# A change to a kernel

A Trainium2 kernel in raw Bass. Each change is traced through the code before it is run; then its result is given, and at the end why.

## The inputs

From the reference program:

~~~python
D_MODEL = 2048
BATCH = 1
SEQ = 256
DEPTH = 1
DEC_BATCH = 1
DEC_SEQ = 1024
PAST_LEN = 512
GRID_W = 64
NA_HEADS = 16
HEAD_DIM = 64
NA_WIDTH = NA_HEADS * HEAD_DIM
POOL_WINDOWS = (2, 4, 8, 16)
N_POOL = len(POOL_WINDOWS)
POOL_WIDTH = D_MODEL // 2
POOL_GROUP = POOL_WIDTH // N_POOL
MIX_WIDTH = NA_WIDTH + POOL_WIDTH
IN_WIDTH = 3 * NA_WIDTH + POOL_WIDTH
NA_MAX_ROWS = 8
NA_COLS = 16
Q_BLOCK_ROWS_MAX = 8
Q_BLOCK_COLS = 16
CTX_Q_BLOCK = 128
N_EXPERTS = 16
EC_CAPACITY_FACTOR = 2
D_EXPERT = 1024
N_MOD = 6
RMS_EPS = 1e-6
NEG_INF = -1e30
kernel_name = "hybrid_na_pool_ec_diffusion_step"
_drawn_inputs = setup_inputs
def setup_inputs(seed: int = 0) -> dict:
    key = jax.random.key(seed)
    ks = jax.random.split(key, 20)
    nrm = lambda k, shape, s: jax.random.normal(k, shape, jnp.float32) * s
    return {
        'x_prompt': nrm(ks[0], (BATCH, SEQ, D_MODEL), 1.0),
        'x_sample': nrm(ks[1], (DEC_BATCH, DEC_SEQ, D_MODEL), 1.0),
        'cache_k': nrm(ks[2], (DEC_BATCH, DEPTH, PAST_LEN, NA_HEADS, HEAD_DIM), 1.0),
        'cache_v': nrm(ks[3], (DEC_BATCH, DEPTH, PAST_LEN, NA_HEADS, HEAD_DIM), 1.0),
        'c': nrm(ks[4], (DEC_BATCH, D_MODEL), 1.0),
        'c_ctx': nrm(ks[5], (D_MODEL,), 1.0),
        'w_mod': nrm(ks[6], (DEPTH, D_MODEL, N_MOD * D_MODEL), D_MODEL ** -0.5),
        'b_mod': nrm(ks[7], (DEPTH, N_MOD * D_MODEL), 0.02),
        'norm_mix': 1.0 + nrm(ks[8], (DEPTH, D_MODEL), 0.02),
        'norm_ffn': 1.0 + nrm(ks[9], (DEPTH, D_MODEL), 0.02),
        'w_in': nrm(ks[10], (DEPTH, D_MODEL, IN_WIDTH), D_MODEL ** -0.5),
        'rpb': nrm(ks[11], (DEPTH, NA_HEADS, 2 * NA_MAX_ROWS - 1, 2 * NA_COLS - 1), 0.1),
        'w_pool': nrm(ks[12], (DEPTH, N_POOL, POOL_GROUP, POOL_GROUP), POOL_GROUP ** -0.5),
        'pool_scale': 1.0 + nrm(ks[13], (DEPTH, POOL_WIDTH), 0.1),
        'w_out': nrm(ks[14], (DEPTH, MIX_WIDTH, D_MODEL), MIX_WIDTH ** -0.5),
        'w_router': nrm(ks[15], (DEPTH, D_MODEL, N_EXPERTS), D_MODEL ** -0.5),
        'w_gate': nrm(ks[16], (DEPTH, N_EXPERTS, D_MODEL, D_EXPERT), D_MODEL ** -0.5),
        'w_up': nrm(ks[17], (DEPTH, N_EXPERTS, D_MODEL, D_EXPERT), D_MODEL ** -0.5),
        'w_down': nrm(ks[18], (DEPTH, N_EXPERTS, D_EXPERT, D_MODEL), D_EXPERT ** -0.5),
        'norm_final': 1.0 + nrm(ks[19], (D_MODEL,), 0.02),
    }
def setup_inputs(seed=0):
    import zlib
    import numpy as np
    out = dict(_drawn_inputs(seed))
    spreads = {}
    factors = {'norm_mix': 2.837,
     'rpb': 8.0,
     'norm_final': 8.427,
     'cache_k': 8.0,
     'cache_v': 8.0,
     'norm_ffn': 4.887}
    for name, (base, spread) in spreads.items():
        noise = np.random.default_rng([zlib.crc32(name.encode()), seed]).standard_normal(out[name].shape)
        drawn = base * np.exp(spread * noise) if base else spread * noise
        out[name] = __import__('jax').numpy.asarray(drawn.astype(out[name].dtype))
    for name, factor in factors.items():
        out[name] = (out[name] * factor).astype(out[name].dtype)
    return out
~~~

## The kernel

This version passes the check below. Parts that the changes do not touch are left out, as marked.

~~~python
from contextlib import ExitStack
import numpy as np
import concourse.bass as bass
from concourse import mybir
ACT = mybir.ActivationFunctionType
ALU = mybir.AluOpType
AX = mybir.AxisListType
F32 = mybir.dt.float32
F32R = mybir.dt.float32r
U32 = mybir.dt.uint32
ds = bass.ds
P = 128
D = 2048
KD = D // P
LAT, CTX = 1024, 256
TOK = LAT + CTX
PAST = 512
H, DH = 16, 64
NA_W = H * DH
IN_W = 4096
MIX_W = 2048
GRID_W, ROWS = 64, 16
WIN_R, WIN_C = 8, 16
QR, QC = 8, 16
KR, KC = 12, 32
NKL = KR * KC
NKEY = NKL + PAST
# ... lines 28 to 31 left out
CAP = CAP_L + CAP_C
# ... lines 33 to 36 left out
TPG = GT // P
CH = 4096
CW = CH // KD
AHEAD = 1
FIRST = 16
COLB = (0, 8, 24, 32)
KIND = (0, 1, 1, 2)
BOFF = (16, 8, 0)
def block_diffusion_step(nc, xcat, condT, bmodT, normmT, normfT, nfin, poolsT, w_mod, w_in, wpool,
                         w_out, wrT, w_gate, w_up, w_down, kcT, vcache, biasE, masks, invcnt, identity,
                         y_prompt, y_sample, new_k, new_v):
    projT = nc.dram_tensor("projT", [IN_W, TOK], F32, kind="Internal").ap()
    mixhi_d = nc.dram_tensor("mixhi", [MIX_W, TOK], F32, kind="Internal").ap()
    mixlo_d = nc.dram_tensor("mixlo", [MIX_W, TOK], F32, kind="Internal").ap()
# ... lines 51 to 53 left out
    with ExitStack() as top:
        def sem(name):
            return top.enter_context(nc.semaphore(name))
        def sb(name, shape, dt=F32):
            return top.enter_context(nc.sbuf_tensor(name, shape, dt))
        ps = top.enter_context(nc.psum_tensor("ps", [P, 8, 512], F32))
        ident = sb("ident", [P, P])
# ... lines 61 to 83 left out
def mod_first(nc, sem, v):
    ps, ident, modT, bmod, cT, nmT, mulT, addT = (v[n] for n in
# ... lines 86 to 94 left out
    with nc.sbuf_tensor("m_raw", [P, 2, CH], F32) as raw, nc.sbuf_tensor("m_row", [2, 2, CW], F32) as row, \
            nc.Block() as block:
        @block.sync
        def _(sp):
# ... lines 99 to 110 left out
        def _(act):
# ... lines 112 to 114 left out
        def _(pe):
# ... lines 116 to 130 left out
        def _(dve):
# ... lines 132 to 147 left out
def input_projection(nc, sem, v):
    ps, ident, modT, bmod, cT, mulT, addT = (v[n] for n in ("ps", "ident", "modT", "bmod", "cT", "mulT", "addT"))
# ... lines 150 to 172 left out
    with ExitStack() as ctx:
        def sb(name, shape, dt=F32):
            return ctx.enter_context(nc.sbuf_tensor(name, shape, dt))
# ... lines 176 to 193 left out
        def _(sp):
# ... lines 195 to 219 left out
        def _(pool):
# ... lines 221 to 231 left out
        def _(act):
            def square(g, t):
# ... lines 234 to 236 left out
                nc.scalar.activation(ps[:, 4:8, :].rearrange("p b n -> p (b n)"), xt[:, t % 2, :], ACT.Square,
                                     accum_out=stat[:, t % 2, 0:1]).then_inc(x_square, 1)
                act.wait_ge(x_rms, g * (3 * TPG) + 3 * t + 1)
                nc.scalar.activation(stat[:, t % 2, 1:2], stat[:, t % 2, 0:1], ACT.Sqrt).then_inc(x_rms, 1)
            def make_hi(g, n, s):
                act.wait_ge(w_loaded[s], g * (8 * NCH) + (n - s) * 8 + 16)
                for q in range(NP):
                    act.wait_ge(piece_used, g * (NCH * NP) + n * NP + (q + 1))
                    nc.scalar.activation(piece(whi, s, q), piece(raw, s, q), ACT.Copy).then_inc(w_hi_made, 1)
# ... lines 246 to 259 left out
        def _(dve):
            for n, (what, credit) in enumerate(((piece_used, SLOTS), (w_lo_made, SLOTS), (sums_read, 4),
                                                (mod_read, 1))):
                nc.vector.memset(tmp[:, 0, 64 * n:64 * n + 64], 0.0).then_inc(what, credit)
            dve.wait_ge(mod_read, 1)
            def scale_tile(g, t):
                st = stat[:, t % 2, :]
                at = g * (3 * TPG) + 3 * t
                dve.wait_ge(x_square, g * TPG + t + 1)
                nc.vector.tensor_scalar(st[:, 0:1], st[:, 0:1], 1.0 / D, EPS, ALU.mult, ALU.add).then_inc(x_rms, 1)
                dve.wait_ge(x_rms, at + 2)
                nc.vector.reciprocal(st[:, 0:1], st[:, 1:2]).then_inc(x_rms, 1)
                dve.wait_ge(x_rms, at + 3)
                nc.vector.tensor_scalar(xt[:, t % 2, :], xt[:, t % 2, :], st[:, 0:1], None, ALU.mult
                                        ).then_inc(x_scaled, 1)
            def modulate_tile(g, t):
                c = g if t >= 3 else 0
                def multiply_add(b):
# ... lines 278 to 286 left out
                    nc.vector.tensor_tensor(t3, t3, a, ALU.add).then_inc(h_step, 1)
                multiply_add(0)
                for b in range(4):
# ... lines 290 to 292 left out
                    nc.vector.tensor_tensor(hlo[:, 4 * b:4 * b + 4, t * P:t * P + P],
                                            tmp[:, b % 2, :].rearrange("p (k n) -> p k n", k=4),
                                            hhi[:, 4 * b:4 * b + 4, t * P:t * P + P].bitcast(F32),
                                            ALU.subtract).then_inc(h_made, 1)
            def make_lo(g, n, s):
                for q in range(NP):
                    dve.wait_ge(w_hi_made, g * (NCH * NP) + n * NP + (q + 1))
                    nc.vector.tensor_tensor(piece(wlo, s, q), piece(raw, s, q), piece(whi, s, q).bitcast(F32),
                                            ALU.subtract).then_inc(w_lo_made, 1)
# ... lines 302 to 307 left out
            def mod_sums(g, n):
                dve.wait_ge(mod_in, g * (NCH * 16) + n * 16 + 16)
                dve.wait_ge(mod_turned, g * NCH + n + AHEAD)
                for k in range(KD):
                    for c in range(2):
                        w = modraw[:, k * CW:(k + 1) * CW]
                        if k == 0:
                            ins = nc.vector.tensor_scalar(acc[:, c, :], w, cT[:, k, c:c + 1], None, ALU.mult)
                        else:
                            dve.wait_ge(mod_step, g * (2 * KD * NCH) + n * (2 * KD) + 2 * (k - 1) + c + 1 + AHEAD)
                            ins = nc.vector.scalar_tensor_tensor(out=acc[:, c, :], in0=w,
                                                                 scalar=cT[:, k, c:c + 1], in1=acc[:, c, :],
                                                                 op0=ALU.mult, op1=ALU.add)
                        ins.then_inc(mod_step, 1)
            def chunk(g, n, s, following=True):
# ... lines 323 to 327 left out
                dve.wait_ge(mod_turned, g * NCH + n + 1 + AHEAD)
                at = g * (2 * NCH) + n * 2 + MB0
                nc.vector.tensor_tensor(modT[:, ds(at, 2), :], ps[:, 4, 0:4].rearrange("p (b c) -> p b c", c=2),
                                        bmod[:, ds(at, 2), :], ALU.add).then_inc(mod_read, 1)
# ... lines 332 to 344 left out
        def _(pe):
            with pe.Fori(0, 2) as g:
                for t in range(TPG):
                    pe.wait_ge(x_scaled, g * TPG + t + 1)
                    for b in range(4):
# ... lines 350 to 353 left out
                        for k in range(4):
                            kk = 4 * b + k
                            last = nc.tensor.transpose(ps[:, b, k * P:k * P + P],
                                                       xt[:, t % 2, kk * P:kk * P + P], ident[:])
                        last.then_inc(x_turned, 1)
                with pe.Fori(0, NCH // 2) as i:
                    pe.wait_ge(h_made, g * (4 * TPG) + 4 * TPG)
                    for s in range(2):
# ... lines 362 to 377 left out
                        pe.wait_ge(mod_step, g * (2 * KD * NCH) + i * (4 * KD) + (s + 1) * 2 * KD + AHEAD)
# ... lines 379 to 383 left out
                                                        start=True, stop=True)
                        last.then_inc(mod_turned, 1)
def attention(nc, sem, v):
    ps, ident, projT = v["ps"], v["ident"], v["projT"]
    J = H // 2
    W = 10
    LW = 8
    U = 2 * W
# ... lines 392 to 397 stand in the diff
    q_hi_made = sem("a_q_hi_made")
    k_hi_made = sem("a_k_hi_made")
    q_lo_made = sem("a_q_lo_made")
    k_lo_made = sem("a_k_lo_made")
    vc_in = [sem(f"a_vc_in{h}") for h in range(2)]
    v_in = sem("a_v_in")
    v_laid = sem("a_v_laid")
    kx_in = sem("a_kx_in")
    bias_in = [sem(f"a_bias_in{h}") for h in range(2)]
# ... lines 407 to 426 stand in the diff
    pool_step = sem("a_pool_step")
    mean_stored = sem("a_mean_stored")
# ... lines 429 to 441 stand in the diff
        mask = sb("mask", [P, 6, NKL])
        brow = sb("brow", [P, 2, 16 * 48])
        bias = sb("bias", [P, 2, 6, NKL])
        vc = sb("vc", [P, PAST // P, P])
        qraw = sb("qraw", [P, TOK])
        kraw = sb("kraw", [P, KCOL])
        q8 = sb("q8", [P, TOK])
        qst = sb("qst", [P, 2, TOK], F32R)
# ... lines 450 to 463 stand in the diff
        inv = sb("inv", [P, TOK])
# ... lines 465 to 474 stand in the diff
                sp.wait_ge(q_lo_made, j * 2 + h)
                sp.wait_ge(k_lo_made, j * 2 + h)
                for half in range(2):
                    f = slice(half * DH, half * DH + DH)
                    sp.dma_start(qraw[f, :], projT[ds(j * P + h * DH, DH), :]).then_inc(kq_in, 16)
                    sp.dma_start(kraw[f, 0:TOK], projT[ds(j * P + (NA_W + h * DH), DH), :]).then_inc(kq_in, 16)
                    sp.dma_start(kraw[f, TOK:KCOL], v["kcT"][ds(j * P + h * DH, DH), :]).then_inc(kq_in, 16)
            def load_cached_values(j, h):
# ... lines 483 to 494 stand in the diff
            for h in range(2):
                sp.dma_start(brow[:, h, :], v["biasE"][h]).then_inc(bias_in[h], 16)
            for h in range(2):
                load_cached_values(0, h)
            sp.dma_start(kx[:], rows(1, 0, LAT, CTX)).then_inc(kx_in, 16)
# ... lines 500 to 529 stand in the diff
            pool.dma_start(pd[:, 0:KD], v["normmT"]).then_inc(mean_stored, 16)
            nc.gpsimd.memset(pu[:], 0.0).then_inc(pool_step, 1)
            def make_lo(j, h):
                pool.wait_ge(k_hi_made, j * 2 + (h + 1))
                nc.gpsimd.tensor_tensor(kll[:, h, :], kraw[:], khh[:, h, :].bitcast(F32), ALU.subtract
                                        ).then_inc(k_lo_made, 1)
# ... lines 536 to 542 stand in the diff
                        a0 = 4 * (1 - rb)
                        nc.gpsimd.tensor_tensor(
                            bias[:, h, 3 * rb + kind, :].rearrange("p (r c) -> p r c", c=KC),
                            b3[:, a0:a0 + KR, BOFF[kind]:BOFF[kind] + KC],
                            mask[:, 3 * rb + kind, :].rearrange("p (r c) -> p r c", c=KC), ALU.add
                        ).then_inc(bias_made, 1)
            make_lo(0, 0)
            pool.wait_ge(mask_in, 16)
# ... lines 551 to 553 left out
            for w in range(len(POOLW)):
                PER = w + 5
                pool.wait_ge(mean_stored, w * 32 + FIRST)
                pool.dma_start(inv[:], v["invcnt"][w:w + 1, :].broadcast_to([P, TOK])).then_inc(u_in, 16)
                base_u = w * (16 + 64) + 16
                with pool.Fori(0, 2) as i:
# ... lines 560 to 562 left out
                    for dst, src, n in SEG:
                        pool.dma_start(pu[:, dst:dst + n],
                                       projT[ds(i * P + (3 * NA_W + 2 * w * P), P), src:src + n]).then_inc(u_in, 16)
                    pool.wait_ge(u_in, i * 32 + (base_u + 32))
                    src = pu[:]
                    lo, hi = 0, PW
                    for m in range(w + 1):
                        a, b = (1, 0) if m == 0 else (1 << (m - 1), 1 << (m - 1))
                        lo, hi = lo + a, hi - b
                        dst = pc[:, m % 2, :]
                        if m:
                            pool.wait_ge(pool_step, i * PER + (steps + m))
                        nc.gpsimd.tensor_tensor(dst[:, lo:hi], src[:, lo - a:hi - a], src[:, lo + b:hi + b], ALU.add
                                                ).then_inc(pool_step, 1)
                        src = dst
                    pool.wait_ge(pool_step, i * PER + (steps + w + 1))
                    other = pc[:, (w + 1) % 2, :]
                    for s0, d0, ln in SEG:
                        nc.gpsimd.tensor_tensor(other[:, s0:s0 + ln], src[:, s0:s0 + ln], inv[:, d0:d0 + ln],
                                                ALU.mult).then_inc(pool_step, 1)
                    pool.wait_ge(pool_step, i * PER + (steps + w + 3))
                    for s0, d0, ln in SEG:
                        nc.gpsimd.tensor_tensor(pd[:, d0:d0 + ln], other[:, s0:s0 + ln], pu[:, s0:s0 + ln],
                                                ALU.subtract).then_inc(pool_step, 1)
                    pool.wait_ge(pool_step, i * PER + (steps + w + 5))
                    pool.dma_start(v["mean_d"][ds(i * P + 2 * w * P, P), :], pd[:]).then_inc(mean_stored, 16)
# ... lines 589 to 594 left out
        def _(act):
            def scale_q(j, h):
                act.wait_ge(kq_in, j * 192 + (96 * h + 96))
                act.wait_ge(q_lo_made, j * 2 + h)
                nc.scalar.activation(q8[:, 0:LAT].rearrange("p (b r c) -> p b r c", b=4, c=QC),
                                     qraw[:, 0:LAT].rearrange("p (r b c) -> p b r c", b=4, c=QC), ACT.Copy,
                                     scale=float(DH) ** -0.5).then_inc(q_scaled, 1)
                nc.scalar.activation(q8[:, LAT:TOK], qraw[:, LAT:TOK], ACT.Copy, scale=float(DH) ** -0.5
                                     ).then_inc(q_scaled, 1)
            def q_high(j, h, units):
                act.wait_ge(scored, units)
# ... lines 606 to 630 stand in the diff
                    nc.scalar.activation(V[:, n, :, :], ps[:, 7, :].rearrange("p (r f) -> p r f", r=4), ACT.Copy
# ... lines 632 to 653 stand in the diff
                        q_high(j, 1, j * U + 1)
                    if u == 11:
# ... lines 656 to 727 stand in the diff
                nc.vector.tensor_copy(khh[:, h, :], kraw[:]).then_inc(k_hi_made, 1)
            def q_low(j, h):
                dve.wait_ge(q_hi_made, j * 2 + (h + 1))
                nc.vector.tensor_tensor(qst[DH:P, h, :], q8[DH:P, :], qst[DH:P, h, :].bitcast(F32), ALU.subtract
# ... lines 732 to 794 stand in the diff
            def values(j, u):
                h, latent, b = unit(u)
                f = slice(h * DH, h * DH + DH)
# ... lines 798 to 827 stand in the diff
            for n in range(NB):
                batch(0, n, True)
            for u in range(3):
                scores(0, u)
            turn(0, 0)
            with pe.Fori(0, J) as j:
# ... lines 834 to 843 stand in the diff
    NCH = D // CW
    NP = 4
    SLOTS = 2 * NP
    NG = len(POOLW)
    THIRDS = ((0, 512), (512, 512), (1024, 256))
    pool_consts = sem("o_pool_consts")
    mean_in = [sem(f"o_mean_in{s}") for s in range(2)]
# ... lines 851 to 867 left out
    with nc.sbuf_tensor("gate_row", [P, 2, D], F32) as gate_row:
        with ExitStack() as ctx:
            def sb(name, shape, dt=F32):
                return ctx.enter_context(nc.sbuf_tensor(name, shape, dt))
            wp = sb("wp", [P, 8, 256])
            psc = sb("psc", [P, 8])
            mean = sb("mean", [P, 2, 2, TOK])
            pl = sb("pl", [P, 2, TOK])
            plhi = sb("plhi", [P, 2, TOK], F32R)
            pllo = sb("pllo", [P, 2, TOK], F32R)
            block = ctx.enter_context(nc.Block())
            @block.sync
            def _(sp):
# ... lines 881 to 887 left out
                for g in range(NG):
                    for b in range(2):
# ... lines 890 to 894 left out
                        sp.dma_start(mixhi_d[r:r + P, :], plhi[:, n % 2].bitcast(F32)).then_inc(pooled_stored[n % 2], 16)
                        sp.dma_start(mixlo_d[r:r + P, :], pllo[:, n % 2].bitcast(F32)).then_inc(pooled_stored[n % 2], 16)
# ... lines 897 to 899 left out
            def _(pe):
                for c in range(2):
                    for b in range(4):
                        if c:
                            pe.wait_ge(gate_read, b + 1)
                        for k in range(4):
                            col = modT[:, 32 + 4 * b + k, c:c + 1].broadcast_to([P, P])
                            last = nc.tensor.matmul(ps[:, b, k * P:k * P + P], col, ident[:], start=True, stop=True)
# ... lines 908 to 923 left out
            def _(act):
# ... lines 925 to 932 left out
            def _(dve):
# ... lines 934 to 938 left out
                for n in range(8):
                    for t, (t0, tn) in enumerate(THIRDS):
# ... lines 941 to 943 left out
                        nc.vector.tensor_scalar(pl[:, n % 2, t0:t0 + tn], ps[:, t, 0:tn], psc[:, n:n + 1], None,
                                                ALU.mult).then_inc(pooled_scaled, 1)
# ... lines 946 to 950 left out
        with ExitStack() as ctx:
            def sb(name, shape, dt=F32):
                return ctx.enter_context(nc.sbuf_tensor(name, shape, dt))
# ... lines 954 to 967 left out
            def _(sp):
# ... lines 969 to 971 left out
                sp.sem_inc(y_ready, AHEAD)
# ... lines 973 to 985 left out
            def _(pool):
                def store_y(g, n, s):
                    pool.wait_ge(y_ready, g * (NCH * TPG) + n * TPG + TPG + AHEAD)
# ... lines 989 to 1005 left out
            def _(act):
                with act.Fori(0, 2) as g:
                    with act.Fori(0, NCH // 2) as i:
                        for s in range(2):
                            act.wait_ge(w_loaded[s], g * (NCH * 8) + i * 16 + 16)
                            for q in range(NP):
# ... lines 1012 to 1015 left out
                                nc.scalar.activation(whi[:, s, q * QP:(q + 1) * QP], raw[:, s, q * QP:(q + 1) * QP],
                                                     ACT.Copy).then_inc(w_hi_made, 1)
            @block.vector
            def _(dve):
# ... lines 1020 to 1029 left out
                def add_tile(g, n, t, s):
                    at = g * (NCH * TPG) + n * TPG + t
# ... lines 1032 to 1058 left out
            def _(pe):
# ... lines 1060 to 1077 left out
def router(nc, sem, v):
    ps, ident, modT, nfT, mulT, addT = (v[n] for n in ("ps", "ident", "modT", "nfT", "mulT", "addT"))
# ... lines 1080 to 1101 left out
    with ExitStack() as ctx:
        def sb(name, shape, dt=F32):
            return ctx.enter_context(nc.sbuf_tensor(name, shape, dt))
# ... lines 1105 to 1126 left out
        def _(sp):
# ... lines 1128 to 1134 left out
        def _(pool):
# ... lines 1136 to 1141 left out
        def _(act):
# ... lines 1143 to 1163 left out
        def _(pe):
# ... lines 1165 to 1205 left out
        def _(dve):
# ... lines 1207 to 1215 left out
            def scale_tile(t):
                st = stat[:, t % 2, :]
# ... lines 1218 to 1276 left out
def experts(nc, sem, v):
    ps, ident, modT, mulT, addT = (v[n] for n in ("ps", "ident", "modT", "mulT", "addT"))
# ... lines 1279 to 1312 left out
    with ExitStack() as ctx:
        def sb(name, shape, dt=F32):
            return ctx.enter_context(nc.sbuf_tensor(name, shape, dt))
# ... lines 1316 to 1344 left out
        def _(sp):
# ... lines 1346 to 1358 left out
        def _(pool):
# ... lines 1360 to 1394 left out
        def _(act):
# ... lines 1396 to 1447 left out
        def _(dve):
# ... lines 1449 to 1459 left out
            def build_xs(n, groups):
                for r in groups:
                    k0, k1 = GROUPS[r]
                    nk = k1 - k0
                    turned = ps[:, r % 3, 0:nk * CAP].rearrange("p (k n) -> p k n", k=nk)
# ... lines 1465 to 1498 left out
            def h_low(e, j, b):
                dve.wait_ge(h_hi, e * KF + 2 * j + b + 1)
                hi, full = h[:, 2 * j + b, 0:CAP].bitcast(F32), hf[:, b, :]
# ... lines 1502 to 1559 left out
        def _(pe):
# ... lines 1561 to 1568 left out
            def turn_xs(n, groups, banks_free):
                pe.wait_ge(gathered, n * 32 + 32)
                for r in groups:
# ... lines 1572 to 1576 left out
                    for k in range(k0, k1):
                        at = (k - k0) * CAP
                        nc.tensor.transpose(ps[:, r % 3, at:at + CAP_L], xg_l[:, k * P:k * P + P], ident[:])
                    for k in range(k0, k1):
                        at = (k - k0) * CAP
# ... lines 1582 to 1584 left out
            def expert(e, last_expert=False):
                for c in range(NCH):
                    s = c % 2
                    done = e * EP + c * NP + SLOTS
                    if c < NUP:
# ... lines 1590 to 1593 left out
                        for b in range(2):
# ... lines 1595 to 1597 left out
                            for k in range(KD):
                                if k % 8 == 0:
                                    pe.wait_ge(w_lo_made, done + 2 * b + k // 8 + 1)
                                at = k * CW + b * P
# ... lines 1602 to 1634 left out
def final_norm(nc, sem, v):
# ... lines 1636 to 1644 left out
    with ExitStack() as ctx:
        def sb(name, shape, dt=F32):
            return ctx.enter_context(nc.sbuf_tensor(name, shape, dt))
# ... lines 1648 to 1654 left out
        def _(sp):
# ... lines 1656 to 1662 left out
        def _(pool):
            for t in range(NT):
                pool.wait_ge(y_made, t + 1)
                rows = v["y_sample"][t * P:t * P + P, :] if t * P < LAT else v["y_prompt"][t * P - LAT:t * P - LAT + P, :]
# ... lines 1667 to 1670 left out
        def _(act):
# ... lines 1672 to 1680 left out
        def _(dve):
            dve.wait_ge(gain_in, 16)
            for t in range(NT):
                st = stat[:, t % 2, :]
# ... lines 1685 to 1699 left out
    for rb in range(2):
# ... lines 1701 to 1710 left out
    rows = []
# ... lines 1712 to 1764 left out
~~~

## The check

Each version is built for the chip and then run in the instruction-level simulator with its race detector on. The run must end, and the outputs must be finite and agree with the reference within bounds. A version can fail by a data race, a semaphore race, a deadlock, NaN or inf, wrong values, a read of memory that it has not written, or a refusal by the build. The simulator fills memory that was never written with NaN and refuses most reads of bytes that still belong to an earlier tile.

## Change 1, to the kernel above

~~~diff
--- before.py
+++ after.py
@@ -392,6 +392,7 @@
     CB = CTX // P
     KCOL = TOK + PAST
     NB = 5
+    OWN = 512 - NKL
     mask_in = sem("a_mask_in")
     kq_in = sem("a_kq_in")
     q_scaled = sem("a_q_scaled")
@@ -407,20 +408,20 @@
     bias_made = sem("a_bias_made")
     scored = sem("a_scored")
     maxed = sem("a_maxed")
+    biased = sem("a_biased")
     negmax_ready = sem("a_negmax_ready")
     exped = sem("a_exped")
-    summed = sem("a_summed")
     inverted = sem("a_inverted")
-    probs_ready = sem("a_probs_ready")
     turned = sem("a_turned")
-    copied_a = sem("a_copied_a")
-    copied_b = sem("a_copied_b")
+    copied = sem("a_copied")
     valued = sem("a_valued")
+    out_scaled = sem("a_out_scaled")
+    out_turned = sem("a_out_turned")
     out_hi = sem("a_out_hi")
     out_lo = sem("a_out_lo")
     batch_turned = sem("a_batch_turned")
     batch_read = sem("a_batch_read")
-    att_stored = [sem(f"a_att_stored{h}") for h in range(2)]
+    att_stored = sem("a_att_stored")
     newk_stored = sem("a_newk_stored")
     newv_stored = sem("a_newv_stored")
     u_in = sem("a_u_in")
@@ -429,13 +430,12 @@
     PADL = 8
     SEG = ((PADL, 0, LAT), (PADL + LAT + 2 * PADL, LAT, CTX))
     PW = LAT + CTX + 4 * PADL
+    ORDER = [(True, 0), (True, 1), (True, 2), (True, 3), (False, 0), (True, 4), (True, 5), (True, 6), (True, 7), (False, 1)]
     def unit(u):
         h, w = divmod(u % U, W)
-        return (h, True, w) if w < LW else (h, False, w - LW)
+        return (h, *ORDER[w])
     def lat_before(u):
-        return LW * (u // W) + min(u % W, LW)
-    def maxed_before(u):
-        return u + lat_before(u)
+        return LW * (u // W) + sum(latent for latent, _ in ORDER[:u % W])
     with ExitStack() as ctx:
         def sb(name, shape, dt=F32):
             return ctx.enter_context(nc.sbuf_tensor(name, shape, dt))
@@ -450,14 +450,14 @@
         khh = sb("khh", [P, 2, KCOL], F32R)
         kll = sb("kll", [P, 2, KCOL], F32R)
         vT = sb("vT", [P, TOK])
-        vL = sb("vL", [P, 4 * 512 + CTX])
+        vL = sb("vL", [P, 4, KC * ROWS])
         kx = sb("kx", [P, CTX])
         V = sb("V", [P, 4, 4, P])
         Vx = sb("Vx", [P, CB, P])
         Kx = sb("Kx", [P, CB, P])
-        T = sb("T", [P, 2, NKL])
         pr = sb("pr", [P, 4, NKEY])
         prT = sb("prT", [P, 2, NKEY])
+        pairs = sb("a_pairs", [P, W, P])
         athi = sb("athi", [P, TOK], F32R)
         atlo = sb("atlo", [P, TOK], F32R)
         st = sb("a_st", [P, 4, 8])
@@ -465,10 +465,22 @@
         pu = sb("pu", [P, PW])
         pc = sb("pc", [P, 2, PW])
         pd = sb("pd", [P, TOK])
-        BATCH_AT = {12 + 2 * n: n for n in range(4)}
+        BATCH_AT = {12: 0, 14: 1, 17: 2, 19: 3}
         block = ctx.enter_context(nc.Block())
         def rows(section, j, first=0, n=TOK):
             return projT[ds(j * P + section * NA_W, P), first:first + n]
+        def scores_of(u):
+            return ps[:, 2 * (u % 2):2 * (u % 2) + 2, :].rearrange("p b n -> p (b n)")
+        def turned_pair(w):
+            return ps[:, 6, P + (w % 2) * P:2 * P + (w % 2) * P]
+        def tokens_of(t, w):
+            latent, b = ORDER[w]
+            if not latent:
+                return t[:, LAT + b * P:LAT + b * P + P]
+            cb, rb = b // 2, b % 2
+            return t[:, 0:LAT].rearrange("p (r c) -> p r c", c=GRID_W)[:, rb * QR:rb * QR + QR, cb * QC:cb * QC + QC]
+        def as_tokens(t, w):
+            return t.rearrange("p (r c) -> p r c", c=QC) if ORDER[w][0] else t
         @block.sync
         def _(sp):
             def load_head(j, h):
@@ -483,12 +495,9 @@
                 sp.dma_start(vc[:, :, h * DH:h * DH + DH],
                              v["vcache"][:, ds(j * P + h * DH, DH)].rearrange("(b p) f -> p b f", p=P)
                              ).then_inc(vc_in[h], 16)
-            def store_outputs(j, h):
-                f = slice(h * DH, h * DH + DH)
-                for dst, src in ((v["mixhi_d"], athi), (v["mixlo_d"], atlo)):
-                    sp.dma_start(dst[ds(j * P + h * DH, DH), :], src[f, :].bitcast(F32)).then_inc(att_stored[h], 16)
-            for s in (out_lo, valued, turned, probs_ready, att_stored[0], att_stored[1], newk_stored):
-                sp.sem_inc(s, AHEAD)
+            for s, credit in ((out_scaled, AHEAD), (valued, AHEAD), (turned, AHEAD), (att_stored, AHEAD),
+                              (newk_stored, AHEAD), (out_turned, W), (out_lo, 2)):
+                sp.sem_inc(s, credit)
             load_head(0, 0)
             sp.dma_start(vT[:], rows(2, 0)).then_inc(v_in, 16)
             sp.dma_start(mask[:], v["masks"]).then_inc(mask_in, 16)
@@ -500,30 +509,28 @@
             with sp.Fori(0, J) as j:
                 load_head(j, 1)
                 sp.wait_ge(batch_read, j * NB + NB)
-                sp.wait_ge(v_laid, j * 5 + 5)
                 sp.dma_start(vT[:], rows(2, j + 1)).then_inc(v_in, 16)
                 sp.dma_start(v["new_v"][:, ds(j * P, P)].rearrange("(b p) f -> p b f", p=P), Vx[:]
                              ).then_inc(newv_stored, 16)
+                sp.dma_start(v["new_k"][:, ds(j * P, P)].rearrange("(b p) f -> p b f", p=P), Kx[:]
+                             ).then_inc(newk_stored, 16)
+                sp.dma_start(kx[:], rows(1, j + 1, LAT, CTX)).then_inc(kx_in, 16)
                 for h in range(2):
                     sp.wait_ge(bias_made, j * 12 + 6 * (h + 1))
                     sp.dma_start(brow[:, h, :], v["biasE"][ds(j * 2 + 2 + h, 1)].rearrange("a p n -> (a p) n")
                                  ).then_inc(bias_in[h], 16)
                 load_head(j + 1, 0)
-                sp.wait_ge(batch_read, j * NB + (NB + 1))
-                sp.wait_ge(out_lo, j * U + W + AHEAD)
-                store_outputs(j, 0)
+                sp.wait_ge(valued, j * U + W + AHEAD)
                 load_cached_values(j + 1, 0)
-                sp.wait_ge(batch_read, j * NB + 2 * NB)
-                sp.dma_start(v["new_k"][:, ds(j * P, P)].rearrange("(b p) f -> p b f", p=P), Kx[:]
-                             ).then_inc(newk_stored, 16)
-                sp.dma_start(kx[:], rows(1, j + 1, LAT, CTX)).then_inc(kx_in, 16)
+                sp.wait_ge(valued, j * U + U + AHEAD)
                 load_cached_values(j + 1, 1)
-                sp.wait_ge(out_lo, j * U + U + AHEAD)
-                store_outputs(j, 1)
+                sp.wait_ge(out_lo, j * W + W + 2)
+                for dst, src in ((v["mixhi_d"], athi), (v["mixlo_d"], atlo)):
+                    sp.dma_start(dst[ds(j * P, P), :], src[:].bitcast(F32)).then_inc(att_stored, 16)
             for s, n in ((kq_in, 96 * (2 * J + 1)), (v_in, 16 * (J + 1)), (kx_in, 16 * (J + 1)),
                          (vc_in[0], 16 * (J + 1)), (vc_in[1], 16 * (J + 1)), (bias_in[0], 16 * (J + 1)),
                          (bias_in[1], 16 * (J + 1)), (newk_stored, 16 * J + AHEAD),
-                         (newv_stored, 16 * J), (att_stored[0], 32 * J + AHEAD), (att_stored[1], 32 * J + AHEAD)):
+                         (newv_stored, 16 * J), (att_stored, 32 * J + AHEAD)):
                 sp.wait_ge(s, n)
         @block.gpsimd
         def _(pool):
@@ -536,7 +543,7 @@
             def make_bias(j, h, first=False):
                 pool.wait_ge(bias_in[h], j * 16 + 16)
                 if not first:
-                    pool.wait_ge(maxed, (j - 1) * maxed_before(U) + maxed_before(W * h + LW))
+                    pool.wait_ge(biased, (j - 1) * (2 * LW) + LW * (h + 1))
                 b3 = brow[:, h, :].rearrange("p (a b) -> p a b", b=48)
                 for rb in range(2):
                     for kind in range(3):
@@ -606,25 +613,28 @@
                 act.wait_ge(q_scaled, j * 4 + (2 * h + 2))
                 nc.scalar.activation(qst[:, h, :], q8[:], ACT.Copy).then_inc(q_hi_made, 1)
             def exps(j, u):
-                s = u % 2
                 act.wait_ge(negmax_ready, j * U + (u + 1))
                 if u >= 3:
                     act.wait_ge(turned, j * U + (u - 3) + AHEAD)
                 sums = st[:, u % 4, :]
                 if unit(u)[1]:
-                    nc.scalar.activation(pr[:, u % 4, 0:NKL], T[:, s, :], ACT.Exp, bias=sums[:, 2:3],
-                                         accum_out=sums[:, 3:4])
-                    nc.scalar.activation(pr[:, u % 4, NKL:NKEY], ps[:, 2 + s, :], ACT.Exp, bias=sums[:, 2:3],
-                                         accum_out=sums[:, 4:5]).then_inc(exped, 1)
+                    nc.scalar.activation(pr[:, u % 4, 0:NKEY], scores_of(u)[:, OWN:OWN + NKEY], ACT.Exp,
+                                         bias=sums[:, 2:3], accum_out=sums[:, 3:4]).then_inc(exped, 1)
                 else:
-                    nc.scalar.activation(pr[:, u % 4, 0:CTX], ps[:, 2 + s, 0:CTX], ACT.Exp, bias=sums[:, 2:3],
-                                         accum_out=sums[:, 5:6]).then_inc(exped, 1)
-            def copy_a(j, u):
+                    nc.scalar.activation(pr[:, u % 4, 0:CTX], scores_of(u)[:, 512:512 + CTX], ACT.Exp,
+                                         bias=sums[:, 2:3], accum_out=sums[:, 3:4]).then_inc(exped, 1)
+            def copy_turned(j, u):
                 act.wait_ge(turned, j * U + (u + 1) + AHEAD)
                 if u:
                     act.wait_ge(valued, j * U + (u - 1) + AHEAD)
-                n = 512 if unit(u)[1] else CTX
-                nc.scalar.activation(prT[:, u % 2, 0:n], ps[:, 4, 0:n], ACT.Copy).then_inc(copied_a, 1)
+                n = NKEY if unit(u)[1] else CTX
+                nc.scalar.activation(prT[:, u % 2, 0:n], ps[:, 4:6, :].rearrange("p b n -> p (b n)")[:, 0:n], ACT.Copy
+                                     ).then_inc(copied, 1)
+            def pair_high(j, w):
+                act.wait_ge(out_turned, j * W + (w + 1 + W))
+                if w == 0:
+                    act.wait_ge(att_stored, j * 32 + AHEAD)
+                nc.scalar.activation(tokens_of(athi, w), as_tokens(turned_pair(w), w), ACT.Copy).then_inc(out_hi, 1)
             def read_batch(j, n, first=False):
                 act.wait_ge(batch_turned, j * NB + (n + 1))
                 if n < 4:
@@ -632,22 +642,33 @@
                                          ).then_inc(batch_read, 1)
                 else:
                     if not first:
-                        act.wait_ge(newk_stored, (j - 1) * 16 + AHEAD)
+                        act.wait_ge(newk_stored, j * 16 + AHEAD)
                         act.wait_ge(newv_stored, j * 16)
                     nc.scalar.activation(Kx[:], ps[:, 7, 0:CTX].rearrange("p (b f) -> p b f", b=CB), ACT.Copy)
                     nc.scalar.activation(Vx[:], ps[:, 7, CTX:2 * CTX].rearrange("p (b f) -> p b f", b=CB), ACT.Copy
                                          ).then_inc(batch_read, 1)
+            def lay_values(j, n):
+                if n == 0:
+                    act.wait_ge(v_in, j * 16 + 16)
+                    act.wait_ge(batch_turned, j * NB)
+                nc.scalar.activation(vL[:, n, :].rearrange("p (r c) -> p r c", c=KC),
+                                     vT[:, 0:LAT].rearrange("p (r c) -> p r c", c=GRID_W)[:, :, COLB[n]:COLB[n] + KC],
+                                     ACT.Copy).then_inc(v_laid, 1)
             scale_q(0, 0)
             q_high(0, 0, 0)
+            for n in range(4):
+                lay_values(0, n)
             for n in range(NB):
                 read_batch(0, n, True)
             for u in range(3):
                 exps(0, u)
-            copy_a(0, 0)
+            copy_turned(0, 0)
             with act.Fori(0, J) as j:
                 for u in range(U):
-                    copy_a(j, u + 1)
+                    copy_turned(j, u + 1)
                     exps(j, u + 3)
+                    if u > W:
+                        pair_high(j, u - W - 1)
                     if u == 0:
                         scale_q(j, 1)
                     if u == 1:
@@ -656,72 +677,49 @@
                         scale_q(j + 1, 0)
                     if u == 12:
                         q_high(j + 1, 0, j * U + W)
+                    if 5 <= u < 9:
+                        lay_values(j + 1, u - 5)
                     if u in BATCH_AT:
                         read_batch(j + 1, BATCH_AT[u])
                 read_batch(j + 1, 4)
+                pair_high(j, W - 1)
         @block.vector
         def _(dve):
             def stats(j, u):
-                s = u % 2
                 h, latent, b = unit(u)
-                m = maxed_before(u)
                 maxima = st[:, u % 4, :]
                 if u % W == 0:
                     dve.wait_ge(bias_made, j * 12 + 6 * (u // W + 1))
                 dve.wait_ge(scored, j * U + (u + 1))
                 n = 512 if latent else CTX
-                nc.vector.tensor_reduce(maxima[:, 1:2], ps[:, 2 + s, 0:n], AX.X, ALU.max).then_inc(maxed, 1)
                 if latent:
-                    nc.vector.tensor_tensor_reduce(T[:, s, :], ps[:, s, 0:NKL],
-                                                   bias[:, h, 3 * (b % 2) + KIND[b // 2], :], 1.0,
-                                                   -3.0e38, ALU.add, ALU.max, maxima[:, 0:1]).then_inc(maxed, 1)
-                    dve.wait_ge(maxed, j * maxed_before(U) + (m + 2))
+                    own = scores_of(u)[:, OWN:512]
+                    nc.vector.tensor_tensor_reduce(own, own, bias[:, h, 3 * (b % 2) + KIND[b // 2], :], 1.0,
+                                                   -3.0e38, ALU.add, ALU.max, maxima[:, 0:1]).then_inc(biased, 1)
+                nc.vector.tensor_reduce(maxima[:, 1:2], scores_of(u)[:, 512:512 + n], AX.X, ALU.max).then_inc(maxed, 1)
+                dve.wait_ge(maxed, j * U + (u + 1))
+                if latent:
+                    dve.wait_ge(biased, j * (2 * LW) + (lat_before(u) + 1))
                     nc.vector.tensor_scalar(maxima[:, 2:3], maxima[:, 0:1], maxima[:, 1:2], -1.0, ALU.max, ALU.mult
                                             ).then_inc(negmax_ready, 1)
                 else:
-                    dve.wait_ge(maxed, j * maxed_before(U) + (m + 1))
                     nc.vector.tensor_scalar(maxima[:, 2:3], maxima[:, 1:2], -1.0, None, ALU.mult
                                             ).then_inc(negmax_ready, 1)
-            def normalise(j, u):
-                s = u % 4
-                latent = unit(u)[1]
+            def output(j, u):
+                h, w = divmod(u, W)
+                s = st[:, u % 4, :]
                 dve.wait_ge(exped, j * U + (u + 1))
-                if latent:
-                    nc.vector.tensor_tensor(st[:, s, 5:6], st[:, s, 3:4], st[:, s, 4:5], ALU.add
-                                            ).then_inc(summed, 1)
-                    dve.wait_ge(summed, j * (2 * LW) + (lat_before(u) + 1))
-                if u >= 2:
-                    dve.wait_ge(probs_ready, j * U + (u - 2) + AHEAD)
-                nc.vector.reciprocal(st[:, s, 6:7], st[:, s, 5:6]).then_inc(inverted, 1)
+                nc.vector.reciprocal(s[:, 4:5], s[:, 3:4]).then_inc(inverted, 1)
+                if h == 0:
+                    dve.wait_ge(out_turned, j * W + (w + 1))
                 dve.wait_ge(inverted, j * U + (u + 1))
-                n = NKEY if latent else CTX
-                nc.vector.tensor_scalar(pr[:, s, 0:n], pr[:, s, 0:n], st[:, s, 6:7], None, ALU.mult
-                                        ).then_inc(probs_ready, 1)
-            def output(j, u):
-                h, latent, b = unit(u)
-                f = slice(h * DH, h * DH + DH)
                 dve.wait_ge(valued, j * U + (u + 1) + AHEAD)
-                if latent:
-                    cb, rb = b // 2, b % 2
-                    hi, lo = (a[f, 0:LAT].rearrange("p (r c) -> p r c", c=GRID_W)
-                              [:, rb * QR:rb * QR + QR, cb * QC:cb * QC + QC] for a in (athi, atlo))
-                    src = ps[f, 6, 0:P].rearrange("p (r c) -> p r c", c=QC)
-                else:
-                    hi, lo = (a[f, LAT + b * P:LAT + b * P + P] for a in (athi, atlo))
-                    src = ps[f, 6, 0:P]
-                if u % W == 0:
-                    dve.wait_ge(att_stored[h], j * 32 + AHEAD)
-                nc.vector.tensor_copy(hi, src).then_inc(out_hi, 1)
-                dve.wait_ge(out_hi, j * U + (u + 1))
-                nc.vector.tensor_tensor(lo, src, hi.bitcast(F32), ALU.subtract).then_inc(out_lo, 1)
-            def lay_values(j):
-                dve.wait_ge(v_in, j * 16 + 16)
-                dve.wait_ge(batch_turned, j * NB)
-                for cb in range(4):
-                    nc.vector.tensor_copy(vL[:, cb * 512:cb * 512 + 512].rearrange("p (r c) -> p r c", c=KC),
-                                          vT[:, 0:LAT].rearrange("p (r c) -> p r c", c=GRID_W)
-                                          [:, :, COLB[cb]:COLB[cb] + KC]).then_inc(v_laid, 1)
-                nc.vector.tensor_copy(vL[:, 4 * 512:], vT[:, LAT:TOK]).then_inc(v_laid, 1)
+                nc.vector.tensor_scalar(pairs[:, w, h * DH:h * DH + DH], ps[:, 6, (u % 2) * DH:(u % 2) * DH + DH],
+                                        s[:, 4:5], None, ALU.mult).then_inc(out_scaled, 1)
+            def pair_low(j, w):
+                dve.wait_ge(out_hi, j * W + (w + 1))
+                nc.vector.tensor_tensor(tokens_of(atlo, w), as_tokens(turned_pair(w), w),
+                                        tokens_of(athi, w).bitcast(F32), ALU.subtract).then_inc(out_lo, 1)
             def k_high(j, h, units):
                 dve.wait_ge(kq_in, j * 192 + (96 * h + 96))
                 dve.wait_ge(scored, units)
@@ -732,63 +730,49 @@
                                         ).then_inc(q_lo_made, 1)
             k_high(0, 0, 0)
             q_low(0, 0)
-            lay_values(0)
-            def copy_b(j, u):
-                if unit(u)[1]:
-                    dve.wait_ge(turned, j * U + (u + 1) + AHEAD)
-                    if u:
-                        dve.wait_ge(valued, j * U + (u - 1) + AHEAD)
-                    nc.vector.tensor_copy(prT[:, u % 2, 512:NKEY], ps[:, 5, 0:NKEY - 512]).then_inc(copied_b, 1)
-            stats(0, 0)
-            stats(0, 1)
-            normalise(0, 0)
-            stats(0, 2)
-            normalise(0, 1)
-            copy_b(0, 0)
+            for u in range(3):
+                stats(0, u)
             with dve.Fori(0, J) as j:
                 for u in range(U):
                     stats(j, u + 3)
-                    copy_b(j, u + 1)
-                    normalise(j, u + 2)
+                    if u > W:
+                        pair_low(j, u - W - 1)
                     output(j, u)
                     if u == 2:
                         k_high(j, 1, j * U + 1)
                     if u in (4, 14):
                         q_low(j + u // 10, 1 - u // 10)
-                    if u == 5:
-                        lay_values(j + 1)
                     if u == 12:
                         k_high(j + 1, 0, j * U + W)
+                pair_low(j, W - 1)
         @block.tensor
         def _(pe):
             def scores(j, u):
-                s = u % 2
                 h, latent, b = unit(u)
                 if u >= 2:
                     pe.wait_ge(exped, j * U + (u - 1))
                 if u % W == 0:
                     pe.wait_ge(q_lo_made, j * 2 + (u // W + 1))
                     pe.wait_ge(k_lo_made, j * 2 + (u // W + 1))
+                out = scores_of(u)
                 if latent:
                     q = qst[:, h, b * P:b * P + P]
                     for n, k in enumerate((khh, kll)):
                         kw = k[:, h, 0:LAT].rearrange("p (r c) -> p r c", c=GRID_W)[
                             :, 4 * (b % 2):4 * (b % 2) + KR, COLB[b // 2]:COLB[b // 2] + KC]
-                        nc.tensor.matmul(ps[:, s, 0:NKL], q, kw, start=(n == 0), stop=(n == 1))
+                        nc.tensor.matmul(out[:, OWN:512], q, kw, start=(n == 0), stop=(n == 1))
                     for n, k in enumerate((khh, kll)):
-                        last = nc.tensor.matmul(ps[:, 2 + s, :], q, k[:, h, TOK:KCOL], start=(n == 0), stop=(n == 1))
+                        last = nc.tensor.matmul(out[:, 512:1024], q, k[:, h, TOK:KCOL], start=(n == 0), stop=(n == 1))
                 else:
                     for n, k in enumerate((khh, kll)):
-                        last = nc.tensor.matmul(ps[:, 2 + s, 0:CTX], qst[:, h, LAT + b * P:LAT + b * P + P],
+                        last = nc.tensor.matmul(out[:, 512:512 + CTX], qst[:, h, LAT + b * P:LAT + b * P + P],
                                                 k[:, h, LAT:TOK], start=(n == 0), stop=(n == 1))
                 last.then_inc(scored, 1)
             def turn(j, u):
-                latent = unit(u)[1]
                 if u:
-                    pe.wait_ge(copied_a, j * U + u)
-                    pe.wait_ge(copied_b, j * (2 * LW) + lat_before(u))
-                pe.wait_ge(probs_ready, j * U + (u + 1) + AHEAD)
-                for c in range(NKEY // P if latent else CB):
+                    pe.wait_ge(copied, j * U + u)
+                pe.wait_ge(exped, j * U + (u + 1))
+                for c in range(NKEY // P if unit(u)[1] else CB):
                     last = nc.tensor.transpose(ps[:, 4 + c // 4, (c % 4) * P:(c % 4) * P + P],
                                                pr[:, u % 4, c * P:c * P + P], ident[:])
                 last.then_inc(turned, 1)
@@ -798,30 +782,33 @@
                 if u % W == 0:
                     pe.wait_ge(vc_in[h], j * 16 + 16)
                     pe.wait_ge(batch_read, j * NB + (NB - 1))
-                if u == LW:
+                if u == 4:
                     pe.wait_ge(batch_read, j * NB + NB)
-                pe.wait_ge(copied_a, j * U + (u + 1))
+                pe.wait_ge(copied, j * U + (u + 1))
                 if latent:
-                    pe.wait_ge(copied_b, j * (2 * LW) + (lat_before(u) + 1))
                     tiles = [V[:, b // 2, b % 2 + c, f] for c in range(3)]
                     tiles += [vc[:, c, f] for c in range(PAST // P)]
                 else:
                     tiles = [Vx[:, c, f] for c in range(CB)]
-                pe.wait_ge(out_lo, j * U + u + AHEAD)
+                if u:
+                    pe.wait_ge(out_scaled, j * U + (u - 1) + AHEAD)
                 for c, t in enumerate(tiles):
-                    last = nc.tensor.matmul(ps[f, 6, 0:P], t, prT[:, u % 2, c * P:c * P + P],
+                    last = nc.tensor.matmul(ps[:, 6, (u % 2) * DH:(u % 2) * DH + DH], prT[:, u % 2, c * P:c * P + P], t,
                                             start=(c == 0), stop=(c == len(tiles) - 1))
                 last.then_inc(valued, 1)
+            def turn_pair(j, w):
+                pe.wait_ge(out_scaled, j * U + (W + w + 1) + AHEAD)
+                pe.wait_ge(out_lo, j * W + (w + 1))
+                nc.tensor.transpose(turned_pair(w), pairs[:, w, :], ident[:]).then_inc(out_turned, 1)
             def batch(j, n, first=False):
                 pe.wait_ge(batch_read, j * NB + n)
-                if n == 0:
-                    pe.wait_ge(v_laid, j * 5 + 5)
                 if n < 4:
-                    tiles = [vL[:, n * 512 + rg * P:n * 512 + rg * P + P] for rg in range(4)]
+                    pe.wait_ge(v_laid, j * 4 + (n + 1))
+                    tiles = [vL[:, n, rg * P:rg * P + P] for rg in range(4)]
                 else:
-                    pe.wait_ge(kx_in, 16 if first else j * 16)
+                    pe.wait_ge(kx_in, j * 16 + 16)
                     tiles = [kx[:, b * P:b * P + P] for b in range(CB)]
-                    tiles += [vL[:, 4 * 512 + b * P:4 * 512 + b * P + P] for b in range(CB)]
+                    tiles += [vT[:, LAT + b * P:LAT + b * P + P] for b in range(CB)]
                 for c, t in enumerate(tiles):
                     last = nc.tensor.transpose(ps[:, 7, c * P:c * P + P], t, ident[:])
                 last.then_inc(batch_turned, 1)
@@ -834,10 +821,13 @@
                 for u in range(U):
                     scores(j, u + 3)
                     turn(j, u + 1)
+                    if u > W:
+                        turn_pair(j, u - W - 1)
                     values(j, u)
                     if u in BATCH_AT:
                         batch(j + 1, BATCH_AT[u])
                 batch(j + 1, 4)
+                turn_pair(j, W - 1)
 def output_projection(nc, sem, v):
     ps, ident, modT = v["ps"], v["ident"], v["modT"]
     xcat, w_out, y_d, mean_d, mixhi_d, mixlo_d = (v[n] for n in ("xcat", "w_out", "y_d", "mean_d", "mixhi_d", "mixlo_d"))
~~~

### Trace

1. The diff, in order.
- Semaphores: `biased`, `copied`, `out_scaled`, `out_turned` arrive; `summed`, `probs_ready`, `copied_a/b` go; `att_stored` becomes one.
- `ORDER` interleaves context units at w=4 and w=9.
- `vL` becomes [P,4,512]; `T` goes; `pairs` [P,10,128] arrives. `BATCH_AT` = {12:0,14:1,17:2,19:3}.
- Scores take banks 2s and 2s+1; probabilities turn into banks 4-5; bank 6 holds values (columns 0-127) and turned pairs (128-383); bank 7 holds batches.
- sp: credits, loads and stores moved. pool: waits on `biased`. act: one exp, whole `copied`, `pair_high`, `lay_values`. dve: in-place bias add, late normalisation, `pair_low`. pe: swapped value matmul, `turn_pair`.

2. Score layout. NKL = 12*32 = 384, so OWN = 128. Local scores sit at 128:512 of the first bank and cached ones at 512:1024, the second bank. Each matmul stays in one bank, and each group of two (`khh`, then `kll`) has its own start. The exp reads 128:1024, which is NKEY = 896 columns over two banks. Context uses 512:768, one bank. The operands are legal.

3. In-place add: `tensor_tensor_reduce(own, own, bias...)` has one PSUM input, one SBUF input and fp32 PSUM output at the same addresses. One PSUM tensor input is within the limit. The next matmul on those bytes has start=True.
`maxed` now counts one per unit and `biased` one per latent unit. For u=4, the context unit, no `biased` wait is used; for u=5 lat_before = 4, wait 5. Latents 0..3 give 4 and unit 5 gives 5: exact. The exp waits on `negmax_ready`, whose producer waited on both `maxed` and `biased`, so the in-place write has landed. For a context unit only `maxed` matters.
Does `lat_before` handle u≥20? stats(j,20): LW*2 + 0 = 16, so it counts from j*16+16+1, and that is unit 0 of the next head. It closes.

4. pe scores wait `exped >= j*U+u-1`, which is exp of u-2, the same parity banks. dve's reads of u-2 precede that exp. Does a vector read of the bank race the scalar read? exp(u) follows negmax(u), which follows both reads. Exp of u-2 on banks 2s while dve works on u-1 in the other pair: distinct banks. It closes.

5. `st` slots: columns 0..2 by stats, 3 by exp, 4 by output, slot u%4. stats(u+3) writes slot (u+3)%4 = (u-1)%4 columns 0-2, last read by exp(u-1): `scored` for u+3 implies exped ≥ u+2, closing it. exp(u+3) writes column 3 of slot u-1, read by dve's reciprocal of u-1. On dve, output(u-1) comes before stats(u+3) in program order, and its `tensor_scalar` waited `inverted` for u-1, so the read of column 3 is complete before. Column 4 is read by the scalar operand of output(u-1); the next write is the reciprocal of u+3, after `valued(u+2)` waits... output(u+2) waited valued(u+2+1), and pe's values(u+2) waited `out_scaled` of u+1, so output(u-1) is complete. It closes.
The scale operand `s[:, 4:5]` waits `inverted`.

6. `pr` slot u%4: exp(u) writes after `turned(u-4)`: wait `turned >= j*U+(u-3)+AHEAD`, where the credit adds one; u-3 turns cover u-4. turn(u) waits `exped >= u+1`. Unit 0 to 2 for j=0 need no wait; for j≥1, exps(j,u+3) covers up to u=22, always ≥3. It closes.
Context pr columns 0:256 are transposed in CB=2 chunks. prT copied 256. It closes.

7. Banks 4-5: turn(u) waits `copied >= j*U+u`, so copy of u-1 has read. copy waits turned(u). prT slot u%2: copy(u) must follow values(u-2), and `valued >= (u-1)+AHEAD` gives units 0..u-2. It closes.

8. Values: `ps[:,6,(u%2)*64:...]` with lhsT = prT chunk [keys,128 queries], rhs = V [keys,64]. Output [queries,64]. The product is right. Both are F32. prT is F32 written from PSUM, fine.
Bank 6 conflicts: readers are dve output, act pair_high, dve pair_low; writers are pe values and turn_pair. values(u) waits `out_scaled >= u-1+1`, i.e. out_scaled for 0..u-2. Output(u-1) may still read bank 6 on dve while values(u) writes bank 6 at other columns.

9. Is this really so? Count: credit AHEAD=1, each output adds one. `out_scaled >= j*U+(u-1)+AHEAD` means j*U+u-1 outputs done, i.e. units 0..u-2. output(u-1) waits `valued >= u-1+1+AHEAD` — that is values(u-1) done. So after values(u-1), dve scales bank 6 columns of parity u-1 across 128 partitions, while pe's values(u) writes bank 6 at the other 64 columns, held only by `copied(u+1)`. The page on PSUM states that a TensorE write and a VectorE read on the same bank and quadrant collide even at disjoint columns. Does another wait on pe, between values(u-1) and values(u), hold for output(u-1)?

10. pe order in trip u: scores(u+3), turn(u+1), turn_pair(u-W-1), values(u). scores(u+3) waits `exped >= u+2`, i.e. unit u+1. exp(u+1) needs negmax(u+1). On dve, stats(u+1) is in trip u-2, before output(u-2). So exp(u+1) does not depend on output(u-1). turn(u+1) waits `copied >= u+1` (copy u) and `exped >= u+2`. copy(u) waits turned(u) and valued(u-2). None includes output(u-1).
For u=1, j=0: values(1) waits out_scaled ≥ 0+1, which the credit meets. The batches and q_low waits at u%W==0 help only there. turn_pair(w) for u>W: it waits `out_scaled >= W+w+1+AHEAD` with w=u-W-1, i.e. u outputs: unit 0..u-1. That does order output(u-1), so the second head's u=11..19 are safe against it; the first head's u=1..9 are not.

11. dve in trip u-1: stats(u+2), then output(u-1). stats(u+2) waits scored(u+2), issued in pe trip u-1 before values(u-1). Then output(u-1) waits `valued` of u-1. pe meanwhile goes on to scores(u+3) and turn(u+1), several matmuls and seven transposes, before values(u). Time usually separates them, but no semaphore does. A race detector that goes by bank orders finds them unordered; one that goes by bytes would see distinct columns 0-63 and 64-127.

12. Similar sharing elsewhere: act's pair_high(w) reads bank 6 columns 128-383 after `out_turned`, while pe's values(u) follows turn_pair(u-W-1) directly with no wait on `out_hi`. pair_high(u-W-1) on ScalarE thus runs precisely when values(u) writes bank 6: pe runs turn_pair then values(u), whose waits (`copied(u)`, `out_scaled` u-2) may already be met, and act is released by the transpose. And dve's pair_low reads bank 6 while act may read it for the next pair: pair_high(w+1) waits only `out_turned`. So bank 6 has three engines unordered.
This is stronger: at u=11, turn_pair(0) increments `out_turned`, and pe's very next instructions are seven matmuls into bank 6 for values(11). In that trip act has copy_turned(12) and exps(14) before pair_high(0), so the exact overlap varies; at the tail, turn_pair(W-1) and the next trip's values(0) are looser.

13. Does the earlier code share a bank across engines? There, bank 6 held one unit and values waited `out_lo` of the previous unit, a full order. Bank 7 reads and batches are chained by `batch_read`. Banks 4-5 are chained by `copied`. So only bank 6 loses its order.

14. Other checks, briefly. turned_pair slot w%2: turn_pair(w) waits `out_lo >= j*W+w+1` with credit 2, so pairs 0..w-2 are done. Exact. `pairs[:, w]` first-head rewrite waits `out_turned >= j*W+w+1` with credit W=10, so previous j's pair w is turned. Exact. `athi` first write waits `att_stored` 32j+1; `atlo` follows `out_hi`. The final `out_lo >= j*W+W+2` is exact.

15. Sync loop: vT reload waits batch_read j*5+5; lay_values(j,3) precedes batch 3, closing it. batch(j+1,4) reads vT context after `kx_in` and `v_in` by way of `v_laid`. kx reload also follows batch_read. newk: wait `j*16+AHEAD` in read_batch(j+1,4) is the call with j+1, so (j+1)*16. Sync issues it each trip after batch_read; no cycle. Credit AHEAD on `newk_stored` with DMA is as coded.
lay_values(j+1,0) at u=5 waits `batch_turned >= (j+1)*5`, already met. Deadlock: pe turn_pair(u-W-1) waits output(u-1), which needs values(u-1), earlier. No cycle.

16. Weighing: arithmetic, counts and space hold as printed. The one fault is the unordered use of PSUM bank 6 by TensorE, VectorE and ScalarE: values(1) against output(0) at once, then values(11) against pair_high(0). The forecast is a data race of the bank-conflict kind; the doubt is whether disjoint columns of one bank are flagged when time keeps them apart.

Verdict before the run: it fails with a data race (chance of passing: 32 in 100).

### Result

The version failed with a data race.

~~~text
PsumBankConflict: PSUM bank conflict (core 0): DVE READ(ps) and the earlier PE WRITE(ps) both use PSUM bank 6, partitions 0-31, and nothing orders them: the earlier instruction is PE instruction #6791 and engine DVE is only synchronized with PE instructions through #6777.
Prior Instruction I-3828 :  PE Matmult out=[dt.float32@ps_set+3136:[[4096, 128], [1, 64]]] in=[dt.float32@vc_set+128:[[512, 128], [1, 64]], dt.float32@prT_set+1408:[[1792, 128], [1, 128]]] start_tensor_calc=False stop_tensor_calc=False tile_size=(128, 128) tile_position=(0, 0) 
Current Instruction I-3353 : DVE TensorScalarPtr wait:S[a_valued]>=R[DVE_tmp_3350] out=[dt.float32@a_pairs_set:[[1280, 128], [1, 64]]] in=[dt.float32@ps_set+3072:[[4096, 128], [1, 64]], dt.float32@a_st_set+4:[[32, 128], [1, 1]]] op0=AluOpType.mult reverse0=False op1=AluOpType.bypass reverse1=False apply_transpose=False is_tensor_scalar_addr=False is_scalar_tensor_tensor=False is_tensor_tensor_scan=False negate_second_output=False  update:S[a_out_scaled]++1
~~~

## Trying a fix

Steps 9 to 12 found this. The DVE read of ps+3072 into a_pairs at offset 0 is output(0). The PE write at ps+3136 is likely values(1), since prT+1408 is slot 1. Bank 6 needs values(u) held behind output(u-1) and, by step 12, behind the last pair's `out_lo`.

~~~diff
--- before.py
+++ after.py
@@ -791,6 +791,6 @@
                 else:
                     tiles = [Vx[:, c, f] for c in range(CB)]
-                if u:
-                    pe.wait_ge(out_scaled, j * U + (u - 1) + AHEAD)
+                pe.wait_ge(out_scaled, j * U + u + AHEAD)
+                pe.wait_ge(out_lo, j * W + max(u - W, 0) + 2)
                 for c, t in enumerate(tiles):
                     last = nc.tensor.matmul(ps[:, 6, (u % 2) * DH:(u % 2) * DH + DH], prT[:, u % 2, c * P:c * P + P], t,
~~~

values(u) now follows output(u-1) and `pair_low` of the pair turned just before it, which itself waited for `pair_high`. `turn_pair` already follows output(u-1), so every pair of engines on bank 6 is ordered, trip ends included. The risk is a deadlock: `pair_high` and `pair_low` in trip u need only `scores(u+3)`, `turn(u+1)` and `turn_pair`, all issued before values(u), so none is seen. A second fault hidden behind the first remains possible. Chance of passing: 84 in 100.

The patched version passed the check.

The run passed, which bears the cause out; the patched version was not run on a chip. The patch cures the fault and gives up the overlap of `values(u)` with output(u-1) and with the last pair's reads. No run tested the `out_lo` line alone. The forecast's "need only" is too narrow: `pair_high` also needs `values(u-1)` and `att_stored`, and the last pair of a head pair also `batch(j+1, 4)`.

## Why change 1 failed

The deciding rule is on the Trainium skill's PSUM page: a bank and quadrant, not columns, must be kept apart between engines. Before the change, `values` waited `out_lo, j * U + u + AHEAD`, so the vector engine had finished with bank 6 before PE wrote it again. A chip is harmed too if the two overlap in time: the page has a TensorE write and a VectorE read on one bank and quadrant raise an error and return wrong data, even at disjoint columns.

The trace in hindsight. The forecast was right. Steps 9 and 10 decided it: the count of outputs 0 to u-2, and no other wait covering output(u-1) in the first head.

Step 10's list, "the first head's u=1..9 are not", leaves out u=10, which has no `turn_pair` and is exposed too. Its "help only there" is false as well: at u=10 `values` waits for `vc_in` and `batch_read`, and the `q_lo_made` wait of `scores(10)` reaches back only to output(4), so none of them covers output(9).

Step 5's "`out_scaled` of u+1" for `values(u+2)` is one unit too far: that wait reached outputs 0 to u. It still covers output(u-1).

Step 12 is false in "bank 6 has three engines unordered" and in its claim that act may read bank 6 for the next pair while `pair_low` reads it. PE is unordered with each of the other two, but `pair_low` waits `out_hi`, and `turn_pair(w+1)` waits for `out_scaled` of unit W+w+1, whose output follows `pair_low(w)` on VectorE.

Its second fault, `pair_high` against `values`, is real by the code, though no run showed it. The patched version closes it with the `out_lo` wait in `values`.

The result settles the doubt on disjoint columns.

To carry over. When a change splits one PSUM bank into alternating column slots and loosens the writer's wait by one unit, check that every access by another engine to that bank and quadrant, including the other slot, is ordered with each TensorE write there: it must end before the write starts or start after the write has ended.
